# A change to a kernel

A Trainium2 kernel in raw Bass. Each change is traced through the code before it is run; then its result is given, and at the end why.

## The inputs

From the reference program:

~~~python
D_MODEL = 1024
BATCH = 1
SEQ = 1024
DEPTH = 2
DEC_BATCH = 8
DEC_SEQ = 1
PAST_LEN = 2048
PAGE_SIZE = 128
N_AB = (DEPTH + 1) // 2
N_C = DEPTH // 2
D_A = D_MODEL // 2
DK_A = 128
H_A = D_A // DK_A
DV_A = D_A // H_A
CHUNK_A = 64
D_B = D_MODEL // 2
HD_B = 64
H_B = D_B // HD_B
N_KV_B = 2
REP_B = H_B // N_KV_B
CMP_BLOCK = 32
CMP_STRIDE = 16
CMP_HIDDEN = 2 * HD_B
SEL_BLOCK = 64
N_SEL = 16
N_LOCAL = 2
WINDOW = 512
WIN_BLOCK = 128
QB_SEL = 64
D_C = D_MODEL
CHUNK_C = 128
G_C = 8
GC_DIM = D_C // G_C
D_FF = 4 * D_MODEL
A_COLS = 4 * D_A
KV_COLS = 2 * N_KV_B * HD_B
B_COLS = D_B + 3 * KV_COLS + 3 * H_B
AB_COLS = A_COLS + B_COLS
ATT_SCALE = HD_B ** -0.5
EPS = 1e-6
BIG = 1e6
kernel_name = "hgrn2_nsa_gmlp_hybrid_step"
_drawn_inputs = setup_inputs
def setup_inputs(seed: int = 0) -> dict:
    key = jax.random.key(seed)
    ks = jax.random.split(key, 32)
    nrm = lambda k, shape, scale: jax.random.normal(k, shape, jnp.float32) * scale
    n_pages = PAST_LEN // PAGE_SIZE
    n_pool = (DEC_BATCH * n_pages * 5) // 4
    w_buf = min(WINDOW, PAST_LEN)
    page_table = jax.random.permutation(ks[0], n_pool)[:DEC_BATCH * n_pages].reshape(DEC_BATCH, n_pages).astype(jnp.int32)
    return {
        "x_prompt": nrm(ks[1], (BATCH, SEQ, D_MODEL), 1.0),
        "x_sample": nrm(ks[2], (DEC_BATCH, DEC_SEQ, D_MODEL), 1.0),
        "cache_cmp_kv": nrm(ks[3], (N_AB, n_pool, PAGE_SIZE, 2, N_KV_B, HD_B), 1.0),
        "cache_sel_kv": nrm(ks[4], (N_AB, n_pool, PAGE_SIZE, 2, N_KV_B, HD_B), 1.0),
        "state_win_kv": nrm(ks[5], (N_AB, DEC_BATCH, w_buf, 2, N_KV_B, HD_B), 1.0),
        "state_hgrn": nrm(ks[6], (N_AB, DEC_BATCH, H_A, DK_A, DV_A), 0.5),
        "page_table": page_table,
        "norm_mix": 1.0 + nrm(ks[7], (DEPTH, D_MODEL), 0.1),
        "norm_ffn": 1.0 + nrm(ks[8], (DEPTH, D_MODEL), 0.1),
        "norm_final": 1.0 + nrm(ks[9], (D_MODEL,), 0.1),
        "w_in_ab": nrm(ks[10], (N_AB, D_MODEL, AB_COLS), D_MODEL ** -0.5),
        "w_out_ab": nrm(ks[11], (N_AB, D_A + D_B, D_MODEL), (D_A + D_B) ** -0.5),
        "hgrn_lower_bounds": nrm(ks[12], (N_AB, D_A), 0.5),
        "hgrn_norm": 1.0 + nrm(ks[13], (N_AB, DV_A), 0.1),
        "cmp_pe": nrm(ks[14], (N_AB, 2, CMP_BLOCK, HD_B), 0.1),
        "cmp_w1": nrm(ks[15], (N_AB, 2, CMP_BLOCK * HD_B, CMP_HIDDEN), (CMP_BLOCK * HD_B) ** -0.5),
        "cmp_w2": nrm(ks[16], (N_AB, 2, CMP_HIDDEN, HD_B), CMP_HIDDEN ** -0.5),
        "w_in_c": nrm(ks[17], (N_C, D_MODEL, 2 * D_C), D_MODEL ** -0.5),
        "ln_c_g": 1.0 + nrm(ks[18], (N_C, D_C), 0.1),
        "ln_c_b": nrm(ks[19], (N_C, D_C), 0.1),
        "w_s": nrm(ks[20], (N_C, G_C, CHUNK_C, CHUNK_C), CHUNK_C ** -0.5),
        "b_s": 1.0 + nrm(ks[21], (N_C, G_C, CHUNK_C), 0.1),
        "w_out_c": nrm(ks[22], (N_C, D_C, D_MODEL), D_C ** -0.5),
        "w_ffn1": nrm(ks[23], (DEPTH, D_MODEL, D_FF), D_MODEL ** -0.5),
        "w_ffn2": nrm(ks[24], (DEPTH, D_FF, D_MODEL), D_FF ** -0.5),
    }
def setup_inputs(seed=0):
    import zlib
    import numpy as np
    out = dict(_drawn_inputs(seed))
    spreads = {}
    factors = {}
    for name, (base, spread) in spreads.items():
        noise = np.random.default_rng([zlib.crc32(name.encode()), seed]).standard_normal(out[name].shape)
        drawn = base * np.exp(spread * noise) if base else spread * noise
        out[name] = __import__('jax').numpy.asarray(drawn.astype(out[name].dtype))
    for name, factor in factors.items():
        out[name] = (out[name] * factor).astype(out[name].dtype)
    return out
~~~

## The kernel

This version passes the check below. Parts that the changes do not touch are left out, as marked.

~~~python
from contextlib import ExitStack
import concourse.bass as bass
from concourse import mybir
F32 = mybir.dt.float32
F32R = mybir.dt.float32r
BF16 = mybir.dt.bfloat16
I32 = mybir.dt.int32
U8 = mybir.dt.uint8
ALU = mybir.AluOpType
ACT = mybir.ActivationFunctionType
AX = mybir.AxisListType
P = 128
D = 1024
SEQ = 1024
NB = 8
T = SEQ + NB
# ... lines 17 to 19 left out
NH = 4
HB = 8
PAST = 2048
WIN = 512
NCMP_P = 63
NCMP_S = 127
# ... lines 26 to 28 left out
UNIT = 1024
def build(nc, x_prompt, x_sample, cache_cmp, cache_sel, state_win, state_hgrn, page_table,
# ... lines 31 to 35 left out
    with ctx:
        A = KT * T * 4
        base = (nc.sbuf_base + 31) // 32 * 32
        R_H = base
        R_X = R_H + A
        R_W = R_X + 2 * A
        R_G = R_W + 2 * 4 * UNIT + 4 * 8 * UNIT
        R_C = R_G + 2 * A
        def at(name, off, shape, dt=F32):
            return nc.alloc_sbuf_tensor_at(name, shape, dt, offset=off)
# ... lines 46 to 55 left out
        def sem(name):
            return ctx.enter_context(nc.semaphore(name))
        psum = ctx.enter_context(nc.psum_tensor("psum", [P, 8, 512], F32))
# ... lines 59 to 70 left out
        lbound = const("lbound", [P, 2, NH])
# ... lines 72 to 133 left out
        dve_c = sem("dve_chain")
        act_c = sem("act_chain")
        s_out = sem("stores")
        chain = {"dve": 0, "act": 0}
        def link(eng, ins):
            s, k = (dve_c, "dve") if eng == "dve" else (act_c, "act")
            chain[k] += 1
            ins.then_inc(s, 1)
            return s, chain[k]
# ... lines 143 to 155 left out
        def sp_units(sp, first, sources, rows=8):
# ... lines 157 to 204 left out
        def t_product(pe, slot, bset, rhs, k0, kn, stride, c0, inc, tiles=None, release=None):
# ... lines 206 to 234 left out
        def n_product(pe, slot, bank, tile, inc, n_inc):
            lo, m = tile * P, (P if tile < NT else NB)
# ... lines 237 to 434 left out
        def last_tile(dve):
            for c in range(3):
                cols = slice(c * TC, (c + 1) * TC)
                ins = dve.tensor_tensor(ftmp[:, 1, cols], pset(1)[:, c, :], fscale[:, cols], ALU.mult)
                if c == 2:
                    ins.then_inc(f_res, 1)
# ... lines 441 to 446 left out
        def dve_ffn(dve, layer, first, behind=None):
# ... lines 448 to 450 left out
            def group(g, behind, thirdwise=False):
                for j in range(4):
# ... lines 453 to 455 left out
                    dve.tensor_tensor(alo[:, j, :], frel[:, j % 2, :], ahi[:, j, :].bitcast(F32),
                                      ALU.subtract).then_inc(f_act, 1)
                for n in range(8):
                    if n % 2 == 0:
                        dve.wait_ge(part_done, g * 4 + (part_base[layer] + n // 2 + 1))
                    else:
                        dve.wait_ge(unit_done, g * 8 + (first + 4 + n // 2 + 1))
# ... lines 463 to 469 left out
                    dve.tensor_tensor(hT[:, n, :], hT[:, n, :], ftmp[:, n % 2, :], ALU.add).then_inc(f_h, 1)
# ... lines 471 to 492 left out
        def sp_gmlp(sp):
# ... lines 494 to 497 left out
            sp.dma_start(lng[:, :], ln_c_g[0:1, :].to_broadcast([P, D])).then_inc(c_in, 16)
            sp.dma_start(lnb[:, :], ln_c_b[0:1, :].to_broadcast([P, D])).then_inc(c_in, 16)
# ... lines 500 to 569 left out
        def act_gmlp(act):
# ... lines 571 to 589 left out
            for k in range(KT):
                act.wait_ge(c_us, k + 1)
                act.activation(uT[:, k, :], uT[:, k, :], ACT.Gelu_apprx_tanh).then_inc(c_u, 1)
# ... lines 593 to 595 left out
            for g in range(8):
                act.wait_ge(c_y, g + 1)
                act.activation(xhi[:, g, :], uT[:, g, :], ACT.Copy).then_inc(c_hi, 1)
        def dve_gmlp(dve):
# ... lines 600 to 608 left out
            for t in range(NT + 1):
                m = P if t < NT else NB
                src = vC[:, t, :] if t < NT else vCs[:, :]
# ... lines 612 to 624 left out
            for t in range(NT + 1):
                m = P if t < NT else NB
                src = vC[:, t, :] if t < NT else vCs[:, :]
# ... lines 628 to 632 left out
                dve.tensor_tensor(src, src, lnb[0:m, :], ALU.add).then_inc(c_vn, 1)
# ... lines 634 to 653 left out
            for n in range(KT):
# ... lines 655 to 659 left out
                dve.tensor_tensor(thirds(hT[:, n, :]), thirds(hT[:, n, :]), pset(n % 2),
                                  ALU.add).then_inc(c_res, 1)
        H = NH * T * 4
# ... lines 663 to 665 left out
        qB = at("qB", R_G + 3 * H, [P, NH, T])
# ... lines 667 to 671 left out
        gateT = at("gateT", R_H + 19296, [56, T])
        wg_raw = at("wg_raw", R_H + 28512, [P, KT, 24])
# ... lines 674 to 679 stand in the diff
        att = at("att", R_H + 19296, [P, 4 * NT, 64])
        hS = at("hS", R_H + 19296, [P, 2, NH, P])
        kbT = at("kbT", R_H + 23392, [P, NH, P])
        hsq = at("hsq", R_H + 25440, [P, NH, P])
        on = at("on", R_H + 27488, [P, NH, P])
# ... lines 685 to 688 left out
        umask = at("umask", R_G + A + 12 * T, [P, 8, P])
        LEVELS = 7
        a_ps = sem("ab_scaled")
        a_ev = sem("ab_activated")
# ... lines 693 to 705 stand in the diff
        V_PAIR = {0: 0, 4: 256}
        AB_END = phases["ab_n"] + 10
        def sp_ab(sp):
# ... lines 709 to 715 left out
                             hT[:, 2 * x:2 * x + 2, :].rearrange("p k t -> p (k t)")).then_inc(s_spill, 16)
            sp_units(sp, phases["ab_t"] + 8, units[8:])
# ... lines 718 to 723 stand in the diff
                sp.wait_ge(a_v, 9 * (x + 2))
                cols = slice(256 * x, 256 * x + 256)
                sp.dma_start(kvs[0:SEQ, cols].rearrange("(i p) c -> p i c", p=P), kvst[:, :, :]).then_inc(a_st, 16)
                sp.dma_start(kvs[SEQ:T, cols], kvst_s[:, :]).then_inc(a_st, 16)
                dst = prompt[x][0, 0].rearrange("(i p) a g d -> p i (a g d)", p=P)
                sp.dma_start(dst, kvst[:, :, :] if x < 2 else kvst[:, 4:8, :]).then_inc(a_st, 16)
                if x < 2:
                    dst = sample[x][0].rearrange("b t a g d -> (b t) (a g d)")
                else:
                    dst = win_sample[0, :, WIN - 1].rearrange("b a g d -> b (a g d)")
                sp.dma_start(dst, kvst_s[:, :]).then_inc(a_st, 16)
        def pe_ab(pe):
            first = phases["ab_t"]
# ... lines 737 to 741 left out
            for u in range(2, 16):
                pe.wait_ge(w_ready, u + 1)
                pe.wait_ge(a_ps, u - 1)
                t_product(pe, u % 4, u % 2, (xhi, xlo), 0, KT, P, 0, unit_done)
            pe.wait_ge(a_wgs, 4)
            pe.wait_ge(a_ps, 15)
# ... lines 748 to 753 left out
            for pair in range(5):
# ... lines 755 to 758 left out
                for t in range(NT + 1):
# ... lines 760 to 762 left out
                    if n == 3:
                        pe.wait_ge(a_ps, 16)
# ... lines 765 to 774 left out
        def act_ab(act):
            act_spread(act, 0, qB[:, NH - 1, :])
            act.wait_ge(s_lb0, 1)
            act.activation(lbound[:, 0, :], lbound[:, 1, :], ACT.Exp).then_inc(s_lb, 1)
            for u in range(12):
                kind, j = u // 4, u % 4
                x = (qT, gT, fT)[kind][:, j, :]
                act.wait_ge(a_ps, u + 1)
                act.activation(x, x, (ACT.Silu, ACT.Silu, ACT.Sigmoid)[kind]).then_inc(a_ev, 1)
            act.wait_ge(a_g, 1)
            act.activation(thirds(gateT[:, :]), psum[0:56, 0:3, 0:TC], ACT.Copy).then_inc(a_gs, 1)
            act.wait_ge(a_g, 2)
            for t in range(NT + 1):
                m = P if t < NT else NB
                act.activation(gates[0:m, t, :], psum[0:m, 6, 24 * t:24 * t + 24], ACT.Sigmoid,
# ... lines 790 to 799 stand in the diff
                .then_inc(a_wgs, 1)
        def dve_bounds(dve):
            dve.wait_ge(s_lb, 1)
            s, v = link("dve", dve.reciprocal(lbound[:, 1, :], lbound[:, 0, :]))
            dve.wait_ge(s, v)
            s, v = link("dve", dve.tensor_tensor(lbound[:, 1, :], lbound[:, 0, :], lbound[:, 1, :], ALU.mult))
# ... lines 806 to 812 stand in the diff
            dve.wait_ge(n_R, 1)
            for u in range(16):
                kind, j = u // 4, u % 4
                dve.wait_ge(unit_done, u + 1)
                dst = thirds((qT, gT, fT, qB)[kind][:, j, :])
                r = thirds(qB[:, NH - 1, :])
                if kind < 3:
                    dve.tensor_tensor(dst, pset(u % 2), r, ALU.mult).then_inc(a_ps, 1)
                else:
                    dve.scalar_tensor_tensor(dst, pset(u % 2), 0.125, r, ALU.mult, ALU.mult).then_inc(a_ps, 1)
                if u == 1:
                    dve_masks(dve)
                if u == 2:
# ... lines 826 to 832 stand in the diff
                                  ALU.mult, ALU.add).then_inc(g_f0, 1)
            for pair in range(5):
                u = phases["ab_n"] + 2 * pair
                for t in range(NT + 1):
# ... lines 837 to 839 left out
                    src = psum[0:(P if t < NT else NB), n % 6, 0:256]
                    if t < NT:
                        dve.wait_ge(part_done, 8 * pair + t + 1)
                        dst = vH[:, t, V_PAIR[pair]:V_PAIR[pair] + 256] if pair in V_PAIR else kvst[:, t, :]
                    else:
                        dve.wait_ge(unit_done, u + 2)
                        dst = vHs[:, V_PAIR[pair]:V_PAIR[pair] + 256] if pair in V_PAIR else kvst_s[:, :]
                    m = P if t < NT else NB
                    dve.tensor_scalar(dst, src, rstd[0:m, 2, t:t + 1], None, ALU.mult).then_inc(a_v, 1)
# ... lines 849 to 896 left out
        def dve_masks(dve):
            dve.wait_ge(s_lm, LM_POOL)
            for b in range(2):
                r = slice(64 * b, 64 * b + 64)
                dve.tensor_copy(diag[r, :], ident[r, r]).then_inc(s_lm, 1)
                dve.tensor_copy(lmask[r, 1, :], umask[r, 0, r]).then_inc(s_lm, 1)
# ... lines 903 to 917 stand in the diff
        hbias = const("hbias", [P, 2])
# ... lines 919 to 922 left out
        cmpmask = const("cmpmask", [P, NT, NCMP_P], BF16)
        m_w = sem("cmp_weights_landed")
        m_kn = sem("new_rows_landed")
# ... lines 926 to 932 left out
        m_xp = sem("row_pairs_ready")
        m_h = sem("cmp_hidden_product")
        m_hg = sem("cmp_hidden_ready")
        m_o = sem("cmp_output_product")
# ... lines 937 to 943 stand in the diff
            return 4 if c == 0 else 8
        GROUPS_BEFORE = [sum(job_tiles(x) for x in range(c)) for c in range(NB + 2)]
        def half_groups(x):
            c, k = divmod(x, 2)
# ... lines 948 to 953 stand in the diff
            pool.memset(cmpmask[:, :, :], 0.0).then_inc(m_cm, 1)
            pool.wait_ge(m_cm, 1)
            pool.affine_select(out=cmpmask[:, :, :], in_=cmpmask[:, :, :], compare_op=ALU.is_ge, fill=NEG,
                               base=-31, pattern=[[P, NT], [-16, NCMP_P]], channel_multiplier=1)\
                .then_inc(m_cm, 1)
        def dve_index(dve):
# ... lines 960 to 962 left out
            for q in range(4):
                r = slice(32 * q, 32 * q + 32)
                dve.tensor_scalar(idx[r, :], v[r, :, q], 32.0, iotm[r, :], ALU.mult, ALU.add).then_inc(m_ix, 1)
# ... lines 966 to 971 left out
        def pages(eng, table, dst, b, tiles, sem_):
# ... lines 973 to 979 left out
        def gather(pool, table, dst, b, sem_):
            view = table.rearrange("n (m e) a g d -> (n m) (e a g d)", e=4)
            for i in range(4):
                pool.indirect_dma_start(out=dst[:, i, :], out_offset=None, in_=view,
                                        in_offset=bass.IndirectOffsetOnAxis(ap=idx[:, b * 4 + i:b * 4 + i + 1], axis=0))\
                    .then_inc(sem_, 16)
        def pool_mid(pool):
            def low(c):
                pool.wait_ge(g_hi, c + 1)
                t = slice(c * P, (c + 1) * P) if c < NT else slice(SEQ, T)
# ... lines 990 to 999 stand in the diff
            def place(l, j):
                n = 4 * l + j
                dve.wait_ge(g_mm, n + 1)
                src = psum[:, 5 + n % 2, :].rearrange("p (x t) -> p x t", x=8)
                dst = att[:, 8 * j:8 * j + 8, :]
                if l == 0:
                    i = dve.tensor_tensor(dst, src, diag[:, :].unsqueeze(1).to_broadcast([P, 8, 64]), ALU.mult)
# ... lines 1007 to 1037 left out
            def permute(c, half):
                dve.wait_ge(m_rows[half], 128 * c)
                dve.wait_ge(m_T, half_groups(2 * c - 1)[min(2 * half + 1, job_tiles(c - 1) // 2 - 1)][0] + 1)
                for e in range(2):
                    ins = dve.tensor_copy(
                        prow[:, 4 * half:4 * half + 4, :, :].rearrange("p m a (e d) -> p m a e d", e=2)[:, :, :, e, :],
                        rows[:, half, :, 256 * e:256 * e + 256].rearrange("p m (a d) -> p m a d", a=4))
                    if e == 0:
                        link("dve", ins)
                ins.then_inc(m_pr, 1)
            def outputs(c):
                dve.wait_ge(m_o, c + 1)
                if c == 0:
                    dve.tensor_copy(kcTp[:, :, :].rearrange("p g n -> p (g n)"), psum[:, 4, 0:2 * NCMP_P]).then_inc(m_oe, 1)
                    dve.tensor_copy(vcp[0:NCMP_P, :, :].rearrange("p g d -> p (g d)"), psum[0:NCMP_P, 4, P:2 * P])\
                        .then_inc(m_oe, 1)
# ... lines 1054 to 1059 stand in the diff
                if c == 0:
                    dve.tensor_copy(hS[:, 0, :, :], src).then_inc(g_S, 1)
# ... lines 1062 to 1064 left out
                for h in range(NH):
                    last = dve.scalar_tensor_tensor(hS[:, c % 2, h, :], hS[:, (c - 1) % 2, h, :],
                                                    fT[:, h, c * P:c * P + 1], src[:, h, :], ALU.mult, ALU.add)
# ... lines 1068 to 1075 left out
            def normed(c):
# ... lines 1077 to 1080 left out
                dve.tensor_tensor(on[:, :, :], psum[:, 7, :].rearrange("p (h e) -> p h e", h=NH),
                                  hss[:, 2, :].unsqueeze(2).to_broadcast([P, NH, P]), ALU.mult).then_inc(g_on, 1)
            dve.wait_ge(unit_done, AB_END)
            dve.wait_ge(g_f0, NH)
            for half in range(2):
                t = slice(512 * half, 512 if half == 0 else T)
                dve.tensor_scalar(kE[:, :, t], fT[:, :, t], -1.0, 1.0, ALU.mult, ALU.add).then_inc(g_k0, 1)
            dve.wait_ge(a_st, 64 * 3)
            dve.wait_ge(s_lm, LM_ALL)
            for l in range(LEVELS):
                if l == 5:
                    outputs(0)
# ... lines 1093 to 1098 stand in the diff
                    sample_state(3 * (l - 3))
                update(l, 1)
                if l in (3, 4, 5):
# ... lines 1102 to 1107 stand in the diff
            permute(3, 1)
            update(LEVELS, 1)
            dve.wait_ge(g_sstd, 1)
            s, v = link("dve", dve.reciprocal(oss[:, 2, :], oss[:, 2, :]))
            dve.wait_ge(s, v)
            s, v = link("dve", dve.tensor_tensor(oss[:, 0, :], oss[:, 0, :], oss[:, 2, :], ALU.mult))
# ... lines 1114 to 1119 stand in the diff
                    outputs((c + 1) // 2 + 1)
                    permute((c + 7) // 2, 0)
# ... lines 1122 to 1124 left out
                dve.wait_ge(g_sq, c + 1)
                dve.tensor_reduce(hss[:, 0, :], hsq[:, :, :], AX.X, ALU.add).then_inc(g_rd, 1)
# ... lines 1127 to 1139 stand in the diff
                c, k = divmod(x, 2)
                for gi, half, g in half_groups(x)[part]:
# ... lines 1142 to 1162 stand in the diff
                if c >= 1:
                    act.wait_ge(g_kv, c)
                act.activation(kbT[:, :, :].rearrange("p h t -> p (h t)"), psum[:, 5, :], ACT.Copy).then_inc(g_kev, 1)
            def high(c):
                act.wait_ge(g_y, c + 1)
                t = slice(c * P, (c + 1) * P)
                act.activation(xhi[:, 0:NH, t], gT[:, :, t], ACT.Copy).then_inc(g_hi, 1)
            def permute(c, half):
                if c == 0:
                    act.wait_ge(m_rowp, 32)
                else:
                    act.wait_ge(m_rows[half], 128 * c)
                    act.wait_ge(m_T, half_groups(2 * c - 1)[min(2 * half + 1, job_tiles(c - 1) // 2 - 1)][0] + 1)
                for e in range(2):
                    ins = act.activation(
# ... lines 1178 to 1181 left out
                ins.then_inc(m_pr, 1)
            def decayed(b):
                for h in range(NH):
                    ins = act.activation(hSs[:, b, h, :], hSs[:, b, h, :], ACT.Copy, scale=fT[:, h, SEQ + b:SEQ + b + 1])
                    if h < NH - 1:
                        link("act", ins)
                ins.then_inc(g_sp, 1)
            act.wait_ge(unit_done, AB_END)
# ... lines 1190 to 1201 stand in the diff
            for b in range(3):
                decayed(b)
            for l in range(2, LEVELS):
# ... lines 1205 to 1212 left out
                if l == 6:
# ... lines 1214 to 1217 left out
                    act.activation(hv[64:P, :, :, 64:P], av[64:P, :, :, :], ACT.Copy).then_inc(g_ha, 1)
                    act.activation(hv[0:64, :, :, 0:64], av[0:64, :, :, :], ACT.Copy).then_inc(g_ha, 1)
# ... lines 1220 to 1258 left out
            act.activation(xhi[:, 0:NH, SEQ:T], gT[:, :, SEQ:T], ACT.Copy).then_inc(g_hi, 1)
# ... lines 1260 to 1264 left out
        def pe_mid(pe):
# ... lines 1266 to 1289 left out
            def transposes(x, gi, half, g):
                c, k = divmod(x, 2)
                pe.wait_ge(m_pr, GROUPS_BEFORE[c] // 4 + half + 1)
                if gi >= 2:
                    pe.wait_ge(m_xp, gi - 1)
                for q in range(4):
                    last = pe.transpose(psum[:, gi % 2, q * P:(q + 1) * P], prow[:, 4 * half + q, 2 * k + g, :],
                                        ident[:, :])
# ... lines 1298 to 1314 stand in the diff
                        transposes(x + 1, *follow[q])
                    if between:
                        between(q)
            def outputs(c):
                n = NCMP_P if c == 0 else NCMP_S
                pe.wait_ge(m_hg, 2 * c + 2)
# ... lines 1321 to 1327 stand in the diff
                                      start=True, stop=True)
# ... lines 1329 to 1335 stand in the diff
                if b >= 1:
                    pe.wait_ge(g_sS, b)
                pe.matmul(psum[:, 7, :], ident[0:NB, b:b + 1].to_broadcast([NB, P]), vHs[:, :],
# ... lines 1339 to 1363 left out
            for gi, r, g in half_groups(0):
                transposes(0, gi, r, g)
# ... lines 1366 to 1372 stand in the diff
                b0 = 3 * (l - 3)
# ... lines 1374 to 1428 left out
        def sp_mid(sp):
# ... lines 1430 to 1436 left out
            for e in range(2):
                sp.dma_start(rows[:, 0, :, 256 * e:256 * e + 256],
                             kvs[0:SEQ, 0:256].rearrange("(m p e) c -> e p m c", p=P, e=2)[e]).then_inc(m_rowp, 16)
            sp.dma_start(pe_rows[:, :], cmp_pe[0].rearrange("k (j e) d -> (k j) (e d)", e=2)).then_inc(m_w, 16)
            sp.dma_start(w2c[:, :, :], cmp_w2[0].rearrange("k p d -> p k d")).then_inc(m_w, 16)
# ... lines 1442 to 1448 left out
            sp.wait_ge(s_out, stores[0])
# ... lines 1450 to 1455 stand in the diff
        kdup = at("kdup", R_G + 32768, [P, NT, 4, 2, 64])
        pbuf = at("pbuf", R_G + 32768, [P, 2, SEQ])
        ptb = at("ptb", R_G + 40960, [P, 2, SEQ])
        qhl = at("qhl", R_W, [P, 2, HB, P], F32R)
        ob = at("ob", R_H + 20480, [P, 2, 512])
        pc = at("pc", R_H + 24576, [P, HB, NCMP_P])
# ... lines 1462 to 1534 left out
        def act_keys(act):
            for n in range(8):
# ... lines 1537 to 1539 left out
                act.activation(kh[:, bg, c], psum[:, 5 + n % 2, :], ACT.Copy).then_inc(p_kd, 1)
# ... lines 1541 to 1548 left out
        def dve_keys_low(dve):
            for n in range(8):
                bg, half = n // 2, n % 2
                dve.wait_ge(p_kd, n + 1)
                c = slice(512 * half, 512 * half + 512)
                dve.tensor_tensor(kl[:, bg, c], psum[:, 5 + n % 2, :], kh[:, bg, c].bitcast(F32), ALU.subtract)\
                    .then_inc(p_kl, 1)
        def query_parts(i):
            parts = []
            for odd in range(2):
                r, o = slice(64 * odd, 64 * odd + 64), slice(64 - 64 * odd, 128 - 64 * odd)
                heads = qhl[:, i % 2, :, :].rearrange("p (j a) t -> p a j t", a=2)[:, odd, :, :]
# ... lines 1561 to 1566 stand in the diff
                act.activation(high, q, ACT.Copy).then_inc(p_qh, 1)
        def dve_queries(dve, i):
            dve.wait_ge(p_qh, 2 * i + 2)
            for q, high, low in query_parts(i):
                dve.tensor_tensor(low, q, high.bitcast(F32), ALU.subtract).then_inc(p_ql, 1)
        def pe_nsa(pe):
# ... lines 1573 to 1578 stand in the diff
                B = 2 * (k % 2)
                if k >= 2:
                    prev = SOFT[k - 2]
                    if jobs[prev][0] == "c":
                        pe.wait_ge(p_cs, jobs[prev][1] + 1)
# ... lines 1584 to 1589 stand in the diff
                    for h in range(HB):
                        r = slice(64 * (h % 2), 64 * (h % 2) + 64)
                        c0 = (h // 2) * NCMP_P
                        last = pe.matmul(psum[:, B + h % 2, c0:c0 + NCMP_P], qB[r, h // 2, i * P:i * P + P],
# ... lines 1594 to 1598 left out
                lo = 0 if kind == "s" else max(0, i - 4)
# ... lines 1600 to 1611 left out
                for b0 in range(0, nb, 4):
# ... lines 1613 to 1622 left out
                    if diag_:
                        c0 = (nb - 1 - b0) * P
# ... lines 1625 to 1655 left out
            def values(n):
# ... lines 1657 to 1670 left out
                else:
                    lo = 0 if kind == "s" else max(0, i - 4)
                    c0 = (128 if kind == "s" else 384) + 64 * (h // 4)
# ... lines 1674 to 1695 left out
        def act_nsa(act):
# ... lines 1697 to 1716 left out
            def evacuate(n):
                kind, i, h = jobs[n]
                if kind == "t":
                    act.wait_ge(p_T, banks_done(n))
                    act.activation(xhi[:, 4:8, i * P:(i + 1) * P],
                                   psum[:, 4 + first_bank[n] % 2, :].rearrange("p (u t) -> p u t", u=4),
                                   ACT.Copy).then_inc(p_ea, 1)
# ... lines 1724 to 1730 left out
                m = NCMP_P if kind == "c" else P
                for b0 in range(0, blocks(jobs[n]), 4):
                    u = first_bank[n] + b0 // 4
                    act.wait_ge(p_T, u + 1)
# ... lines 1735 to 1740 stand in the diff
                    evacuate(n)
                if c < len(SOFT):
# ... lines 1743 to 1750 left out
        def dve_nsa(dve):
            def maxima(n):
# ... lines 1753 to 1756 left out
                if kind == "c":
# ... lines 1758 to 1764 left out
                    dve.tensor_tensor(pc[:, :, :].rearrange("p (a j) n -> p a j n", a=2), s_,
                                      cst[:, 0, :].rearrange("p (a j) -> p a j", a=2).unsqueeze(3)
                                      .to_broadcast([P, 2, 4, NCMP_P]), ALU.subtract).then_inc(p_cs, 1)
# ... lines 1768 to 1774 left out
            def low_half(n):
                kind, i, h = jobs[n]
                dve.wait_ge(p_ea, banks_done(n))
                dve.tensor_tensor(xlo[:, 4:8, i * P:(i + 1) * P],
                                  psum[:, 4 + first_bank[n] % 2, :].rearrange("p (u t) -> p u t", u=4),
                                  xhi[:, 4:8, i * P:(i + 1) * P].bitcast(F32), ALU.subtract).then_inc(p_tl, 1)
            def combine(n):
# ... lines 1782 to 1785 left out
                if kind == "c":
# ... lines 1787 to 1799 left out
                    dve.tensor_tensor(out.rearrange("p (j a d) -> p a j d", j=4, a=2),
                                      psum[:, 6 + gq % 2, :].rearrange("p (j a d) -> p a j d", j=4, a=2),
                                      cst[:, 3, :].rearrange("p (a j) -> p a j", a=2).unsqueeze(3)
                                      .to_broadcast([P, 2, 4, 64]), ALU.mult).then_inc(p_cb, 1)
# ... lines 1804 to 1816 left out
                dve.tensor_tensor(out, out, otmp[:, :], ALU.add).then_inc(p_cb, 1)
# ... lines 1818 to 1991 left out
        def pe_sample_step(pe, x, bank):
            if x == 0:
# ... lines 1994 to 2000 stand in the diff
                for b in range(NB):
                    last = pe.transpose(psum[:, bank, b * R:(b + 1) * R],
                                        qe[:, 2 * b:2 * b + 2, :].rearrange("r g d -> r (g d)"), ident[0:R, 0:R])
            elif x == 3:
                pe.wait_ge(p_ea, step_done(2))
                for b in range(NB):
                    last = pe.matmul(psum[0:R, bank, 0:NCMP_S], qm[:, b, :], kcT_s[:, b, :], start=(b == 0),
# ... lines 2008 to 2015 left out
        def act_sample_step(act, x, bank):
            act.wait_ge(p_T, step_done(x))
            if x == 0:
                act.activation(qs[:, :], psum[0:NB, bank, :], ACT.Copy).then_inc(p_ea, 1)
            elif x == 1:
                act.activation(kn[:, :], psum[:, bank, 0:NB], ACT.Copy).then_inc(p_ea, 1)
            elif x == 2:
                act.activation(qm[:, :, :].rearrange("p b r -> p (b r)"), psum[:, bank, :], ACT.Copy).then_inc(p_ea, 1)
            elif x == 3:
                act.activation(pcs[:, :], psum[0:R, bank, 0:NCMP_S], ACT.Copy).then_inc(p_ea, 1)
            elif x == 4:
                act.wait_ge(sD, DVE_S["pgz"])
                act.activation(pg[:, 1:1 + NCMP_S], psum[0:R, bank, 0:NCMP_S], ACT.Copy).then_inc(p_ea, 1)
            else:
                act.activation(ptc[0:NCMP_S, :], psum[0:NCMP_S, bank, 0:R], ACT.Copy).then_inc(p_ea, 1)
# ... lines 2031 to 2036 left out
        def dve_sample_masks(dve):
            dve.wait_ge(s_m16, 3)
            dve.tensor_copy(gg[:, :].rearrange("r (a b) -> r a b", b=4),
                            m16[:, :].unsqueeze(2).to_broadcast([R, 16, 4])).then_inc(sD, 1)
# ... lines 2041 to 2048 left out
        def dve_expand_queries(dve):
            dve.wait_ge(s_qr, 32)
            dve.tensor_tensor(qe[:, :, :], qrow[:, :].unsqueeze(1).to_broadcast([R, 16, 64]),
                              m16[:, :].unsqueeze(2).to_broadcast([R, 16, 64]), ALU.mult).then_inc(sD, 1)
# ... lines 2053 to 2082 left out
        def pe_sample(pe):
# ... lines 2084 to 2211 left out
            for g in range(2):
                for r in range(4):
                    a, z = slice(64 * g, 64 * g + 64), 64 * (r % 2)
                    c0 = (r // 2) * NB
# ... lines 2216 to 2220 left out
            pe.wait_ge(sD, DVE_S["lo"])
# ... lines 2222 to 2474 left out
        def dve_last(dve):
            dve.wait_ge(y_gr, 16)
            for s in range(NT + 1):
# ... lines 2478 to 2482 left out
                dst = ytok[:, t, :] if t < NT else ytok_s[:, :]
# ... lines 2484 to 2671 left out
~~~

## The check

Each version is built for the chip and then run in the instruction-level simulator with its race detector on. The run must end, and the outputs must be finite and agree with the reference within bounds. A version can fail by a data race, a semaphore race, a deadlock, NaN or inf, wrong values, a read of memory that it has not written, or a refusal by the build. The simulator fills memory that was never written with NaN and refuses most reads of bytes that still belong to an earlier tile.

## Change 1, to the kernel above

~~~diff
--- before.py
+++ after.py
@@ -674,6 +674,7 @@
         wgs = at("wgs", R_H + 29280, [P, KT, 56], F32R)
         fold = at("fold", R_H + 31072, [56, 24])
         kvs = nc.dram_tensor("kv_scratch", [T, 768], F32, kind="Internal").ap()
+        q_spill = nc.dram_tensor("q_spill", [P, NH * T], F32, kind="Internal").ap()
         kE = at("kE", R_X, [P, NH, T])
         hatt = at("hatt", R_X + A, [P, NH, T])
         hSs = at("hSs", R_X + A, [P, NB, NH, P])
@@ -693,13 +694,11 @@
         a_v = sem("ab_token_evacuated")
         a_st = sem("kv_stored")
         a_wg = sem("gate_weights_landed")
-        a_wgh = sem("gate_weights_high")
         a_wgs = sem("gate_weights_split")
         a_g = sem("gates_product")
         a_gs = sem("gates_ready")
         s_lb = sem("lower_bound_exp")
         s_lb0 = sem("lower_bound_shifted")
-        s_lbr = sem("lower_bound_ready")
         s_lm = sem("level_masks")
         T_COLS = [0, 3 * 512, 512, 4 * 512]
         N_COLS = [1024, 2560, 2816, 3072, 1280]
@@ -718,6 +717,8 @@
             sp.wait_ge(s_spill, 16 * 4)
             sp.dma_start(wg_raw[:, :, :], wcols(w, 3328, 24)).then_inc(a_wg, 16)
             sp_units(sp, phases["ab_n"], [wcols(w, N_COLS[j // 2] + P * (j % 2), P) for j in range(10)])
+            sp.wait_ge(a_ps, 16)
+            sp.dma_start(q_spill, qB[:, :, :].rearrange("p h t -> p (h t)")).then_inc(q_mv, 16)
             prompt = [cmp_prompt, sel_prompt, win_prompt]
             sample = [cmp_sample, sel_sample]
             for x in range(3):
@@ -790,10 +791,10 @@
                                scale=rstd[0:m, 2, t:t + 1]).then_inc(a_gs, 1)
         def dve_gate_weights(dve):
             dve.wait_ge(a_wg, 16)
-            dve.memset(fold[:, :], 0.0).then_inc(a_wgh, 1)
+            link("dve", dve.memset(fold[:, :], 0.0))
             dve.tensor_copy(wgs[:, :, 24:32], zeroc[:, 0:1].unsqueeze(2).to_broadcast([P, KT, 8])).then_inc(a_wgs, 1)
-            dve.tensor_copy(wgs[:, :, 0:24], wg_raw[:, :, :]).then_inc(a_wgh, 1)
-            dve.wait_ge(a_wgh, 2)
+            s, v = link("dve", dve.tensor_copy(wgs[:, :, 0:24], wg_raw[:, :, :]))
+            dve.wait_ge(s, v)
             dve.tensor_copy(fold[0:24, :], ident[0:24, 0:24]).then_inc(a_wgs, 1)
             dve.tensor_copy(fold[32:56, :], ident[32:56, 32:56]).then_inc(a_wgs, 1)
             dve.tensor_tensor(wgs[:, :, 32:56], wg_raw[:, :, :], wgs[:, :, 0:24].bitcast(F32), ALU.subtract)\
@@ -806,7 +807,7 @@
             dve.wait_ge(s, v)
             s, v = link("dve", dve.tensor_tensor(lbound[:, 0, :], lbound[:, 1, :], lbound[:, 1, :], ALU.subtract))
             dve.wait_ge(s, v)
-            dve.tensor_scalar(lbound[:, 1, :], lbound[:, 0, :], -1.0, 1.0, ALU.mult, ALU.add).then_inc(s_lbr, 1)
+            link("dve", dve.tensor_scalar(lbound[:, 1, :], lbound[:, 0, :], -1.0, 1.0, ALU.mult, ALU.add))
         def dve_ab(dve):
             small_lb = small[:, 5 * KT + 1:5 * KT + 1 + NH]
             dve.tensor_tensor(lbound[:, 1, :], small_lb, small_lb, ALU.subtract).then_inc(s_lb0, 1)
@@ -826,7 +827,7 @@
                     dve_bounds(dve)
                 if u == 10:
                     dve_gate_weights(dve)
-            dve.wait_ge(s_lbr, 1)
+            dve.wait_ge(dve_c, chain["dve"])
             dve.wait_ge(a_ev, 12)
             for h in range(NH):
                 dve.tensor_scalar(fT[:, h, :], fT[:, h, :], lbound[:, 1, h:h + 1], lbound[:, 0, h:h + 1],
@@ -903,15 +904,17 @@
                 for l in range(2, LEVELS):
                     dve.tensor_tensor(lmask[r, l, :], umask[r, l - 1, r], umask[r, l - 2, r], ALU.subtract)\
                         .then_inc(s_lm, 1)
-        xp = at("xp", R_X + H, [P, 4, SEQ])
+        xp = [at("xp0", R_G + 3 * H, [P, 3, 8, 2, 64]), at("xp1", R_X + H, [P, 3, 8, 2, 64])]
+        wab = [at("wab0", R_G + 3 * H + 12288, [P, 8, P]), at("wab1", R_X + H + 12288, [P, 8, P])]
         w1c = at("w1c", R_X + A + H, [P, 2, 16, P])
         rows = at("rows", R_W, [P, 2, 4, 512])
         prow = at("prow", R_W + 16384, [P, NT, 4, P])
         kcT_s = at("kcT_s", R_W + 32768, [P, NB, NCMP_S])
         vcs = at("vcs", R_W + 36864, [P, NB, P])
-        hid = at("hid", R_H + 29536, [P, 2, 2 * NCMP_S])
+        hid = at("hid", R_H + 29536, [P, 2, 2, 128])
         w2c = at("w2c", R_H + 31584, [P, 2, 64])
         pe_rows = at("pe_rows", R_H + 32096, [32, P])
+        p2s = at("p2s", R_H + 32096, [P, 2, 64])
         kvnew = at("kvnew", R_H + 12288, [NB, 768])
         kcTp = const("kcTp", [P, 2, NCMP_P])
         vcp = const("vcp", [P, 2, 64])
@@ -937,7 +940,9 @@
         m_oe = sem("cmp_output_ready")
         m_pe = sem("pe_transposed")
         m_pv = sem("pe_ready")
-        m_be = sem("cmp_bias_ready")
+        m_df = sem("cmp_operands_made")
+        m_hp = sem("cmp_hidden_joined")
+        q_mv = sem("prompt_queries_moved")
         m_cm = sem("cmp_mask")
         HALVES = 2 * (NB + 1)
         def job_tiles(c):
@@ -948,6 +953,21 @@
             n = job_tiles(c) // 2
             first = GROUPS_BEFORE[c] + k * n
             return [(first + r, r // 2, r % 2) for r in range(n)]
+        MADE_ONCE = 4
+        def made(x):
+            return MADE_ONCE + 2 * (half_groups(x)[-1][0] + 1)
+        def pairs_of(x):
+            return 33 if x < 2 else 64
+        def differences(eng, x):
+            c, k = divmod(x, 2)
+            even, odd, diff = xp[k][:, 0, :, :, :], xp[k][:, 1, :, :, :], xp[k][:, 2, :, :, :]
+            for gi, h, g in half_groups(x):
+                eng.wait_ge(m_xp, gi + 1)
+                lo, hi = (0, 31) if h == 0 else (31, 63)
+                eng.tensor_tensor(diff[:, :, g, lo:hi], even[:, :, g, lo + 1:hi + 1], odd[:, :, g, lo:hi], ALU.subtract)                    .then_inc(m_df, 1)
+                eng.wait_ge(m_df, MADE_ONCE + 2 * gi + 1)
+                m = slice(32 * h, 32 * h + (33 if c == 0 else 32))
+                eng.tensor_tensor(even[:, :, g, m], even[:, :, g, m], odd[:, :, g, m], ALU.subtract).then_inc(m_df, 1)
         def pool_index(pool):
             pool.iota(iot[:, :], pattern=[[0, 1]], base=0, channel_multiplier=1,
                       allow_small_or_imprecise_dtypes=True).then_inc(m_io, 1)
@@ -990,10 +1010,21 @@
                 pool.tensor_tensor(xlo[:, 0:NH, t], gT[:, :, t], xhi[:, 0:NH, t].bitcast(F32), ALU.subtract)\
                     .then_inc(g_lo, 1)
             pool.wait_ge(unit_done, AB_END)
+            pool.wait_ge(q_mv, 16)
+            for k in range(2):
+                pool.memset(xp[k][:, 2, :, :, :], 0.0).then_inc(m_df, 1)
+            pool.wait_ge(m_w, 48)
+            for k in range(2):
+                pool.tensor_tensor(wab[k][:, :, :], w1c[:, k, 0:8, :], w1c[:, k, 8:16, :], ALU.add).then_inc(m_df, 1)
+            pool.wait_ge(m_pv, 4)
+            pool.wait_ge(m_df, MADE_ONCE)
+            for x in range(5):
+                differences(pool, x)
             pool.wait_ge(g_sst, 16)
             pool.wait_ge(g_so, 1)
             hv = hatt[:, :, 0:SEQ].rearrange("p h (c t) -> p c h t", t=P)
             pool.memset(hv[:, :, :, 0:64], 0.0).then_inc(g_z, 1)
+            differences(pool, 5)
             for c in range(NT + 1):
                 low(c)
         def dve_mid(dve):
@@ -1054,6 +1085,22 @@
                 else:
                     dve.tensor_copy(kcT_s[:, c - 1, :], psum[:, 4, 0:NCMP_S]).then_inc(m_oe, 1)
                     dve.tensor_copy(vcs[0:NCMP_S, c - 1, :], psum[0:NCMP_S, 4, P:2 * P]).then_inc(m_oe, 1)
+            def joined(x):
+                c, k = divmod(x, 2)
+                n = pairs_of(x)
+                dve.wait_ge(m_h, x + 1)
+                if c >= 1:
+                    dve.wait_ge(m_o, c)
+                both = psum[:, 2 + k, 256:384].rearrange("p (g m) -> p g m", g=2)[:, :, 0:n]
+                s, v = link("dve", dve.tensor_copy(p2s[:, :, 0:n], both))
+                dve.wait_ge(s, v)
+                for z in range(2):
+                    own_ = psum[:, 2 + k, 128 * z:128 * z + 128].rearrange("p (g m) -> p g m", g=2)[:, :, 0:n]
+                    dst = hid[:, k, :, :].rearrange("p g (m z) -> p z g m", z=2)[:, z, :, 0:min(n, 64)]
+                    ins = dve.tensor_tensor(dst, own_, p2s[:, :, 0:n], ALU.add)
+                    if z == 0:
+                        link("dve", ins)
+                ins.then_inc(m_hp, 1)
             def state(c):
                 dve.wait_ge(g_kv, c + 1)
                 src = psum[:, 6, :].rearrange("p (h e) -> p h e", h=NH)
@@ -1093,6 +1140,8 @@
                 place(l, 0)
                 place(l, 1)
                 update(l, 0)
+                if l >= 3:
+                    joined(l - 3)
                 place(l, 2)
                 place(l, 3)
                 if l in (3, 4, 5):
@@ -1102,6 +1151,7 @@
                     sample_state(3 * (l - 3) + 1)
                     if l < 5:
                         sample_state(3 * (l - 3) + 2)
+            joined(4)
             outputs(1)
             permute(3, 0)
             update(LEVELS, 0)
@@ -1114,6 +1164,8 @@
             dve.wait_ge(s, v)
             dve.scalar_tensor_tensor(gT[:, :, SEQ:T], oss[:, 0, :].rearrange("p (h b) -> p h b", h=NH), hgain,
                                      gT[:, :, SEQ:T], ALU.mult, ALU.mult).then_inc(g_ys, 1)
+            differences(dve, 6)
+            joined(5)
             for c in range(NT):
                 odd = c % 2 == 1
                 if odd:
@@ -1127,13 +1179,22 @@
                 if odd:
                     permute((c + 7) // 2, 1)
                 normed(c)
+                differences(dve, 7 + c)
+                joined(6 + c)
             gated(NT - 1)
+            differences(dve, 15)
+            joined(14)
             outputs(6)
             permute(NB, 0)
             permute(NB, 1)
+            differences(dve, 16)
+            joined(15)
             dve_keys(dve)
+            differences(dve, 17)
+            joined(16)
             outputs(7)
             dve_keys_low(dve)
+            joined(17)
             outputs(8)
         def act_mid(act):
             def pairs(x, part=slice(0, 4)):
@@ -1142,21 +1203,17 @@
                     act.wait_ge(m_T, gi + 1)
                     if c >= 1:
                         act.wait_ge(m_h, x - 1)
-                    act.activation(xp[:, 2 * k + g, :].rearrange("p (e n) -> p e n", e=8)[:, :, 64 * half:64 * half + 64],
-                                   psum[:, gi % 2, :].rearrange("p (n e) -> p e n", e=8), ACT.Copy)\
+                    act.activation(xp[k][:, 0:2, :, g, 32 * half:32 * half + 32],
+                                   psum[:, gi % 2, :].rearrange("p (m z e) -> p z e m", z=2, e=8), ACT.Copy)\
                         .then_inc(m_xp, 1)
             def gelu(x):
                 c, k = divmod(x, 2)
                 n = NCMP_P if c == 0 else NCMP_S
-                act.wait_ge(m_h, x + 1)
+                act.wait_ge(m_hp, x + 1)
                 if c == 0:
-                    act.activation(hbias[:, k:k + 1], psum[:, 2 + k, 64:65], ACT.Copy).then_inc(m_be, 1)
-                    act.wait_ge(m_be, k + 1)
-                    src = psum[:, 2 + k, 0:130].rearrange("p (g n) -> p g n", g=2)[:, :, 0:n]
-                else:
-                    act.wait_ge(m_o, c)
-                    src = psum[:, 2 + k, 0:2 * n].rearrange("p (g n) -> p g n", g=2)
-                act.activation(hid[:, k, 0:2 * n].rearrange("p (g n) -> p g n", g=2), src, ACT.Gelu_apprx_tanh,
+                    s, v = link("act", act.activation(hbias[:, k:k + 1], hid[:, k, 0, 64:65], ACT.Copy))
+                    act.wait_ge(s, v)
+                act.activation(hid[:, k, :, 0:n], hid[:, k, :, 0:n], ACT.Gelu_apprx_tanh,
                                bias=hbias[:, k:k + 1]).then_inc(m_hg, 1)
             def keys(c):
                 act.wait_ge(g_kT, c + 1)
@@ -1190,12 +1247,13 @@
             act.dma_start(w1c[:, :, :, :], cmp_w1[0].rearrange("k (j p) h -> p k j h", p=P)).then_inc(m_w, 16)
             act.dma_start(hSs[:, :, :, :], state_hgrn[0].rearrange("b h d e -> d b h e")).then_inc(g_sin, 16)
             permute(0, 0)
+            act.wait_ge(q_mv, 16)
             pairs(0)
             act.wait_ge(m_pe, 1)
             for k in range(2):
                 for s in range(2):
-                    act.activation(xp[:, 2 * k:2 * k + 2, :].rearrange("p g (e n) -> p g e n", e=8)[:, :, :, 64 + s],
-                                   psum[:, 4, 16 * k + 8 * s:16 * k + 8 * s + 8].unsqueeze(1).to_broadcast([P, 2, 8]),
+                    act.activation(xp[k][:, s, :, :, 32],
+                                   psum[:, 4, 16 * k + 8 * s:16 * k + 8 * s + 8].unsqueeze(2).to_broadcast([P, 8, 2]),
                                    ACT.Copy).then_inc(m_pv, 1)
             act.wait_ge(g_sin, 16)
             act.wait_ge(g_f0, NH)
@@ -1298,17 +1356,23 @@
                 last.then_inc(m_T, 1)
             def half(x, between=None):
                 c, k = divmod(x, 2)
-                n = NCMP_P + 2 if c == 0 else NCMP_S
+                n = pairs_of(x)
                 follow = half_groups(x + 1) if x + 1 < HALVES else []
                 pe.wait_ge(m_xp, half_groups(x)[-1][0] + 1)
-                if c >= 1:
-                    pe.wait_ge(m_hg, x - 1)
-                xv = xp[:, 2 * k:2 * k + 2, :].rearrange("p g (e n) -> p g e n", e=8)
-                o = psum[:, 2 + k, 0:2 * n].rearrange("p (g n) -> p g n", g=2)
+                if c == 0:
+                    pe.wait_ge(m_df, made(x))
+                else:
+                    pe.wait_ge(m_hp, x - 1)
+                terms = ((256, wab[k], 0, 1), (0, w1c[:, k, :, :], 0, 0), (128, w1c[:, k, :, :], 8, 2))
                 for q in range(4):
-                    for j in range(4 * q, 4 * q + 4):
-                        s = j // 8
-                        last = pe.matmul(o, w1c[:, k, j, :], xv[:, :, j % 8, s:s + n], start=(j == 0), stop=(j == 15))
+                    for i in range(6 * q, 6 * q + 6):
+                        c0, weights, first, operand = terms[i // 8]
+                        j = i % 8
+                        if i == 8:
+                            pe.wait_ge(m_df, made(x))
+                        o = psum[:, 2 + k, c0:c0 + 128].rearrange("p (g m) -> p g m", g=2)[:, :, 0:n]
+                        last = pe.matmul(o, weights[:, first + j, :], xp[k][:, operand, j, :, 0:n],
+                                         start=(j == 0), stop=(j == 7))
                     if q == 3:
                         last.then_inc(m_h, 1)
                     if q < len(follow):
@@ -1321,7 +1385,7 @@
                 if c >= 1:
                     pe.wait_ge(m_oe, 2 * c)
                 for g in range(2):
-                    hk = hid[:, 0, g * n:(g + 1) * n]
+                    hk = hid[:, 0, g, 0:n]
                     if c == 0:
                         for r in range(2):
                             pe.matmul(psum[64 * r:64 * r + 64, 4, g * n:(g + 1) * n], w2c[:, 0, :], hk,
@@ -1329,7 +1393,7 @@
                     else:
                         pe.matmul(psum[64 * g:64 * g + 64, 4, 0:n], w2c[:, 0, :], hk, start=True, stop=True)
                 for g in range(2):
-                    last = pe.matmul(psum[0:n, 4, P + 64 * g:P + 64 * g + 64], hid[:, 1, g * n:(g + 1) * n],
+                    last = pe.matmul(psum[0:n, 4, P + 64 * g:P + 64 * g + 64], hid[:, 1, g, 0:n],
                                      w2c[:, 1, :], start=True, stop=True)
                 last.then_inc(m_o, 1)
             def spread(b):
@@ -1366,7 +1430,6 @@
             pe.wait_ge(m_w, 48)
             pe.transpose(psum[:, 4, 0:32], pe_rows[:, :], ident[0:32, 0:32]).then_inc(m_pe, 1)
             level(2)
-            pe.wait_ge(m_pv, 4)
             half(0)
             for l in (3, 4, 5):
                 level(l)
@@ -1450,6 +1513,11 @@
             sp.wait_ge(g_o, NT)
             sp.dma_start(kvp[:, :, :], kvs[0:SEQ, 256:768].rearrange("(i p) c -> p i c", p=P)).then_inc(p_kv, 16)
             sp.dma_start(kvnew[:, :], kvs[SEQ:T, :]).then_inc(m_kn, 16)
+            q_back = q_spill.rearrange("p (h t) -> p h t", h=NH)
+            sp.wait_ge(q_mv, 16)
+            sp.wait_ge(m_h, 17)
+            sp.dma_start(qB[:, :, 0:2 * P], q_back[:, :, 0:2 * P]).then_inc(q_mv, 16)
+            sp.dma_start(qB[:, :, 2 * P:T], q_back[:, :, 2 * P:T]).then_inc(m_kn, 16)
         kh = at("kh", R_G, [P, 4, SEQ], F32R)
         kl = at("kl", R_W + 16384, [P, 4, SEQ], F32R)
         kvp = at("kvp", R_G + 16384, [P, NT, 512])
@@ -1561,6 +1629,8 @@
                 parts.append((qB[r, :, i * P:(i + 1) * P], heads[r, :, :], heads[o, :, :]))
             return parts
         def act_queries(act, i):
+            if i == 2:
+                act.wait_ge(m_kn, 32)
             if i >= 2:
                 act.wait_ge(p_qk, soft_no[job_no[("w", i - 2, HB - heads_of(i - 2))]] + 1)
             for q, high, low in query_parts(i):
@@ -1573,6 +1643,7 @@
             pe.wait_ge(m_oe, 2)
             pe.wait_ge(p_kl, 8)
             pe.wait_ge(m_cm, 2)
+            pe.wait_ge(q_mv, 32)
             def scores(n):
                 kind, i, h = jobs[n]
                 k = soft_no[n]
@@ -1584,6 +1655,8 @@
                     else:
                         pe.wait_ge(p_p, k - 1)
                 if kind == "c":
+                    if i == 2:
+                        pe.wait_ge(m_kn, 32)
                     for odd in range(2):
                         pe.matmul(psum[:, B + odd, 0:4 * NCMP_P].rearrange("p (h n) -> p h n", h=4), identb[:, :],
                                   cmpmask[:, i:i + 1, :].to_broadcast([P, 4, NCMP_P]), start=True, stop=True)
@@ -1735,6 +1808,7 @@
                     w = min(4, blocks(jobs[n]) - b0) * P
                     act.activation(ptb[0:m, k % 2, b0 * P:b0 * P + w], psum[0:m, 4 + u % 2, 0:w], ACT.Copy)\
                         .then_inc(p_ea, 1)
+            act.wait_ge(q_mv, 32)
             act_queries(act, 0)
             for c in range(CYCLES):
                 for n in riders(c):
@@ -1994,7 +2068,6 @@
                 for u in range(4):
                     last = pe.transpose(psum[0:NB, bank, u * P:(u + 1) * P], qB[:, u, SEQ:T], ident[:, :])
             elif x == 1:
-                pe.wait_ge(m_kn, 16)
                 last = pe.transpose(psum[:, bank, 0:NB], kvnew[:, 256:384], ident[0:NB, 0:NB])
             elif x == 2:
                 pe.wait_ge(sD, DVE_S["qe"])
~~~

### Trace

1. Hunks in order.
 - `q_spill`: new DRAM tensor, 128 x 4128 floats.
 - Semaphores `a_wgh` and `s_lbr` go; their producers become `link("dve", ...)` on `dve_c`.
 - `sp_ab`: waits `a_ps` 16, stores qB, increments `q_mv`.
 - `xp` becomes `xp[0]` on qB's bytes and `xp[1]` at R_X + H, with `wab[k]` behind each; `hid` is reshaped and `p2s` added on `pe_rows`.
 - `m_be` goes; `m_df`, `m_hp`, `q_mv` come.
 - `differences` (Pool for x = 0..5, DVE for x = 6..17), `joined` (DVE), and new `pairs`, `gelu` and `half`.
 - `sp_mid` reloads qB on `q_mv` and `m_kn`; new waits in `act_queries`, `pe_nsa`, `scores` and `act_nsa`; `m_kn` 16 is removed from `pe_sample_step`.

2. Space. H = 4 x 1032 x 4 = 16512 bytes. `xp0` takes 3 x 8 x 2 x 64 x 4 = 12288 and `wab0` 4096: 16384 of qB's 16512. `xp1` and `wab1` use R_X + H to R_X + H + 16384, inside R_X + A = R_X + 33024. `hid` is 2048 bytes, 29536 to 31584, where `w2c` starts. `p2s` at 32096 takes 512, to 32608 of 33024. `umask` ends at R_G + 49504, below qB at R_G + 49536.

3. Removed gate and bound semaphores. `s, v = link("dve", dve.tensor_copy(wgs[:, :, 0:24], ...))` is the second link after the fold memset, so waiting v covers both. The later `dve.wait_ge(dve_c, chain["dve"])` counts every earlier DVE link, the last bound included. `a_wgs` still reaches 4: zero columns, two fold copies and the subtract. These hold.

4. Does anything overwrite qB before the spill has read it? SP waits `a_ps` 16, so all 16 units are evacuated. ACT waits `q_mv` 16 before `pairs(0)`, and Pool waits it before its memsets. The full 16 means the data has landed, as the Trainium skill (DMA: Bandwidth & Descriptors) states. The second `q_mv` DMA is issued only after SP has seen 16, so the two do not mix. The reload waits `m_h` 17, the end of half(16), the last reader of `xp[0]` and `wab[0]`.

5. Arithmetic. With even[m] = x[2m] and odd[m] = x[2m+1], the output y[2m] = (Wa+Wb) odd + Wa(even-odd), and y[2m+1] = (Wa+Wb) odd + Wb(even[m+1]-odd[m]). The `terms` tuple gives columns 256, 0 and 128 exactly these operands. `differences` makes diff 0:31 then 31:63 before each even slice is overwritten; even[32:64] is untouched by group h = 0 when c >= 1. For c = 0 the pe columns sit at m = 32, and m 0:33 is covered. diff[31] there is the memset zero and only feeds y[63], beyond the 63 used outputs. Column 64 becomes Wa pe0 + Wb pe1, the bias `gelu` reads. Values agree.

6. `p2s` over `pe_rows`: DVE first writes it after `m_h` 1, on PE after the transpose that reads `pe_rows`. The skill's TensorE page has matmuls complete in program order, so that read is over. PSUM bank 2 + k is read by DVE after `m_h`, and `half(x)` waits `m_hp` x-1 before rewriting it. That closes both.

7. Counts of `m_df`. Two memsets and two adds, all Pool, give 4. Each group adds 2. Groups: x = 0 has 0..1, x = 1 has 2..3, x = 2 has 4..7, x = 4 has 12..15, x = 5 has 16..19, x = 6 has 20..23. So made(4) = 36, made(5) = 44, made(6) = 52. Within one engine the pieces are in order. The hand-off from Pool (x = 5) to DVE (x = 6) has two incrementers: is DVE held until Pool is at 44?

8. DVE's first trip of `differences(dve, 6)` is `eng.wait_ge(m_xp, 21)`, then a subtract that increments `m_df`; the wait for 45 comes only after that increment. So the question is whether `m_xp` 21 implies Pool's 44. Group 20 is evacuated by ACT in `pairs(6)` after `m_T` 21 and `m_h` 5; `m_h` 5 is half(4) only. `m_T` 21 comes from `transposes(x + 1, *follow[0])` inside half(5).

9. half(5) has c = 2, so its opening waits are `m_xp` 20 and `m_hp` 4; the `made(x)` wait there is for c == 0 only. At q = 0 it runs i = 0..5, all of the `wab` term, then transposes group 20. The wait `if i == 8: pe.wait_ge(m_df, made(x))` falls in q = 1. Thus group 20 goes out with no wait for 44. `transposes` itself waits `m_pr` 6 (the permute) and `m_xp` 19, neither from Pool's differences(5).

10. Could another edge close it? Pool runs `wait g_sst`, `wait g_so`, the hatt memset with `g_z`, then `differences(pool, 5)`, then `low(0)`. `g_z` precedes the differences. `low(0)` waits `g_hi` 1, which follows `g_y` from the later DVE chunk loop. So Pool's only signals from that stretch are `m_df` increments 37..44. DVE's printed waits before differences(6) are on `m_h`, `m_o`, `m_rows`, `m_T` 18, `g_sstd` and its chain; ACT's and PE's left-out lines could only wait on Pool there through `m_df`, and no printed line does.

11. Numbers: Pool at 43 with its last subtract running, DVE adds one and the count is 44. PE's wait for 44 passes and it may read even before Pool's last group is written. Likewise Pool at 36 waits for 37 after issuing its diff; DVE's increment can supply it. The waits for 37 to 44 can be met by different increments.

12. Remaining: kvnew and the columns of qB from 2 * P on share `m_kn`; printed waits are for 32, the full sum, so no partial count is read. Sample step 0 and 1 reads rest on the PE's earlier `m_kn` 32 at i == 2; the rider order is left out. The query waits precede i = 0 (`q_mv` 32) and i = 2, and DVE follows ACT by `p_qh`. No waiting cycle shows: joined(0) needs half(0), which needs Pool's 8, which needs `m_pv` 4 from ACT.

13. Weighing: the layout and the algebra close. The `m_df` hand-off stays open, because Pool and DVE increment it without order while Pool and PE wait on it. A happens-before detector should report that as a semaphore race, before any resulting data fault; timing alone might hide it in values.

Verdict before the run: it fails with a semaphore race (chance of passing: 17 in 100).

### Result

The version failed with a semaphore race.

~~~text
SemaphoreRace: DVE (I-5611) increments semaphore 216:cmp_operands_made from 44 to 45 and is not ordered after Pool (I-2628)'s wait for it >= 37, which can be met by Pool (I-2626) (incremented it to 37) and also by this update: on hardware the wait may pass after either.
~~~

## Trying a fix

Steps 7 to 11 already find it. The message's increment from 44 to 45 is DVE's first subtract in `differences(dve, 6)`; Pool's wait for 37 belongs to `differences(pool, 5)`. DVE needs its own wait for `made(5)`, 44, there, which also protects PE's wait for 44 in half(5).

~~~diff
--- before.py
+++ after.py
@@ -1165,4 +1165,5 @@
             dve.scalar_tensor_tensor(gT[:, :, SEQ:T], oss[:, 0, :].rearrange("p (h b) -> p h b", h=NH), hgain,
                                      gT[:, :, SEQ:T], ALU.mult, ALU.mult).then_inc(g_ys, 1)
+            dve.wait_ge(m_df, made(5))
             differences(dve, 6)
             joined(5)
~~~

Pool alone raises `m_df` to 44, after its waits for 37 to 43, so DVE's increment is ordered behind all of them and behind the increments that PE's wait for 44 counts. No cycle is visible: Pool's last groups need `m_xp` 20, `g_sst` and `g_so`, none printed as depending on `differences(dve, 6)`. Counts and space stay the same. The remaining risk is a later fault around the `qB` reload or `m_kn`, whose left-out readers cannot be checked. Chance of passing: 77 in 100.

The patched version passed the check.

The patched version passed, so the run confirms that the wait for 44 orders DVE's increments of `m_df` well enough for the check, and that it closes no waiting cycle; it was not run on a chip. It cures the fault. It gives up a possible overlap: DVE can no longer begin group 20 in `xp[0]` while Pool finishes groups 16 to 19 in `xp[1]`. The printed code shows no second hand-off to mend.

## Why change 1 failed

The deciding rule is settled for waits of at least a count: an increment that the wait did not count is safe if it is ordered after the wait, or after the increments that the wait counted. Before the change `differences` did not exist, and PE went by `m_xp`, which the printed lines raise on ACT alone.

A chip can be harmed too: PE's wait in `half(5)` may pass while Pool's last subtract is still writing `xp[1]` (not run).

The trace in hindsight. Steps 7 to 11 decided it: the two incrementers, the `m_xp` 21 entry, and group 20 leaving `half(5)` before the `made(5)` wait. Recounted, 36, 44, 45, `m_pr` 6 and `m_xp` 19 all hold.

Step 10 is incomplete in "`m_T` 18": `permute(3, 1)` also waits `m_T` 20. Both follow Pool's 36, through the `made(4)` wait in `half(4)`, but neither needs `differences(pool, 5)`. The list also leaves out other printed waits of `dve_mid`, such as those for `unit_done`, `g_f0`, `a_st`, `s_lm` and `g_mm`; no printed line ties any of them to `differences(pool, 5)`.

Step 10 judges left-out ACT and PE lines; the message confirms that none supplied the missing order. Step 12 rests on the left-out rider order; the run of the patched version raised no objection there.

To carry over. When work counted on one semaphore is handed from one engine to another, check for each wait on it that every increment which the wait does not count comes after the wait or after the increments that it counts. A wait on a different semaphore, such as `m_xp` here, gives that order only if its chain passes through the wait in question or through the increments that it counts.
